# A change to a kernel

A Trainium2 kernel in Tile. Each change is traced through the code before it is run; then its result is given, and at the end why.

## The inputs

From the reference program:

~~~python
D_MODEL = 1024
BATCH = 1
SEQ = 1024
DEPTH = 1
GM_WIDTH = D_MODEL
GM_GROUPS = 8
GM_GROUP_DIM = GM_WIDTH // GM_GROUPS
GM_CHUNK = 128
SSM_D_INNER = 2 * D_MODEL
SSM_HEAD_DIM = 64
SSM_HEADS = SSM_D_INNER // SSM_HEAD_DIM
SSM_GROUPS = 8
SSM_HEADS_PER_GROUP = SSM_HEADS // SSM_GROUPS
SSM_STATE = 128
SSM_CONV = 4
SSM_CHUNK = 128
SSM_CONV_DIM = SSM_D_INNER + 2 * SSM_GROUPS * SSM_STATE
N_BRANCH = 2
SPLITS = (
    GM_WIDTH,
    2 * GM_WIDTH,
    3 * GM_WIDTH,
    3 * GM_WIDTH + SSM_D_INNER,
    3 * GM_WIDTH + SSM_D_INNER + SSM_CONV_DIM,
    3 * GM_WIDTH + SSM_D_INNER + SSM_CONV_DIM + SSM_HEADS,
    3 * GM_WIDTH + SSM_D_INNER + SSM_CONV_DIM + SSM_HEADS + D_MODEL,
)
N_IN = 3 * GM_WIDTH + SSM_D_INNER + SSM_CONV_DIM + SSM_HEADS + N_BRANCH * D_MODEL
EPS = 1e-6
kernel_name = "hybrid_gmlp_ssd_gated_merge"
_drawn_inputs = setup_inputs
def setup_inputs(seed: int = 0) -> dict:
    key = jax.random.key(seed)
    ks = jax.random.split(key, 24)
    nrm = jax.random.normal
    L, D = DEPTH, D_MODEL
    dt0 = jnp.exp(jax.random.uniform(ks[10], (L, SSM_HEADS), minval=np.log(1e-3), maxval=np.log(1e-1)))
    return {
        "x": nrm(ks[0], (BATCH, SEQ, D), jnp.float32),
        "c": nrm(ks[1], (BATCH, D), jnp.float32),
        "ada_w": nrm(ks[2], (L, D, 3 * D), jnp.float32) * D ** -0.5,
        "ada_b": 0.01 * nrm(ks[3], (L, 3 * D), jnp.float32),
        "norm_w": 1.0 + 0.1 * nrm(ks[4], (L, D), jnp.float32),
        "w_in": nrm(ks[5], (L, D, N_IN), jnp.float32) * D ** -0.5,
        "gm_ln_w": 1.0 + 0.1 * nrm(ks[6], (L, GM_WIDTH), jnp.float32),
        "gm_ln_b": 0.01 * nrm(ks[7], (L, GM_WIDTH), jnp.float32),
        "gm_ws": nrm(ks[8], (L, GM_GROUPS, GM_CHUNK, GM_CHUNK), jnp.float32) * GM_CHUNK ** -0.5,
        "gm_bs": 1.0 + 0.1 * nrm(ks[9], (L, GM_GROUPS, GM_CHUNK), jnp.float32),
        "conv_w": nrm(ks[11], (L, SSM_CONV, SSM_CONV_DIM), jnp.float32) * SSM_CONV ** -0.5,
        "conv_b": 0.01 * nrm(ks[12], (L, SSM_CONV_DIM), jnp.float32),
        "dt_bias": dt0 + jnp.log(-jnp.expm1(-dt0)),
        "a_log": jnp.log(jax.random.uniform(ks[13], (L, SSM_HEADS), minval=1.0, maxval=16.0)),
        "d_skip": 1.0 + 0.1 * nrm(ks[14], (L, SSM_HEADS), jnp.float32),
        "ssm_norm_w": 1.0 + 0.1 * nrm(ks[15], (L, SSM_D_INNER), jnp.float32),
        "w_proj_a": nrm(ks[16], (L, GM_WIDTH, D), jnp.float32) * GM_WIDTH ** -0.5,
        "w_proj_b": nrm(ks[17], (L, SSM_D_INNER, D), jnp.float32) * SSM_D_INNER ** -0.5,
        "w_out": nrm(ks[18], (L, D, D), jnp.float32) * D ** -0.5,
        "final_norm_w": 1.0 + 0.1 * nrm(ks[19], (D,), jnp.float32),
    }
def setup_inputs(seed=0):
    import zlib
    import numpy as np
    out = dict(_drawn_inputs(seed))
    spreads = {}
    factors = {'ada_b': 5.493,
     'gm_ln_w': 3.422,
     'gm_ln_b': 39.527,
     'conv_b': 24.003,
     'd_skip': 20.294,
     'gm_bs': 2.72}
    for name, (base, spread) in spreads.items():
        noise = np.random.default_rng([zlib.crc32(name.encode()), seed]).standard_normal(out[name].shape)
        drawn = base * np.exp(spread * noise) if base else spread * noise
        out[name] = __import__('jax').numpy.asarray(drawn.astype(out[name].dtype))
    for name, factor in factors.items():
        out[name] = (out[name] * factor).astype(out[name].dtype)
    return out
~~~

## The kernel

This version passes the check below. Parts that the changes do not touch are left out, as marked.

~~~python
from contextlib import ExitStack
import concourse.bass as bass
import concourse.tile as tile
from concourse import mybir
from concourse._compat import with_exitstack
from concourse.masks import make_identity
F32 = mybir.dt.float32
F32R = mybir.dt.float32r
I32 = mybir.dt.int32
AF = mybir.ActivationFunctionType
ALU = mybir.AluOpType
PSUM = bass.MemoryType.PSUM
# ... lines 13 to 18 left out
NG = 8
HPG = 4
# ... lines 21 to 35 left out
):
# ... lines 37 to 83 left out
    def rsqrt(dst, v, tmp):
        V.tensor_scalar(dst.bitcast(I32), v.bitcast(I32), -0.5, float(0x5F3759DF),
                        op0=ALU.mult, op1=ALU.add)
        for _ in range(3):
# ... lines 88 to 108 left out
    hpool = tc.tile_pool(name="hpool", bufs=1, reuse_waits="tile")
# ... lines 110 to 112 left out
    for nm in BN:
        bop[nm] = [[hp.tile([P, 512], F32R, name=f"{nm}{v}{k}", tag=f"{nm}{v}{k}") for k in range(4)] for v in "hl"]
    KS = (0, 4, 1, 5, 2, 6, 3, 7)
# ... lines 116 to 119 left out
    def ax(name, tag="pm"):
        return psum0.tile([P, 512], F32, name=name, tag=tag, bufs=2 if tag == "px" else 1)
# ... lines 122 to 134 left out
    with tc.tile_pool(name="p0", bufs=1, reuse_waits="tile") as p0:
        pxs = {(0, 0): ax("px0_0", "px")}
# ... lines 137 to 156 left out
        at = 0
# ... lines 158 to 190 left out
        def warm(n):
            for _ in range(n):
# ... lines 193 to 221 left out
        def transposes(n, h):
            k = KS[n]
            px = pxs[n, h] if n + h == 0 else ax(f"px{n}_{h}", "px")
            for i in range(4):
                tp(px[:, i * P : (i + 1) * P], xt[4 * h + i][:, k * P : (k + 1) * P], ident)
            pxs[n, h] = px
        def rows_of_h(n, h):
            k, md, px = KS[n], mds[n], pxs[n, h]
# ... lines 230 to 238 left out
            if n + h:
                for t in (hh, hf):
                    pin(A.activation(t, px, AF.Identity, scale=md[:, 1:2], bias=md[:, 0:1]))
            else:
                pin(V.tensor_scalar(hf, px, md[:, 1:2], md[:, 0:1], op0=ALU.mult, op1=ALU.add))
# ... lines 244 to 313 left out
        for _ in range(6):
# ... lines 315 to 323 left out
        for _ in range(2):
# ... lines 325 to 330 left out
        for _ in start:
# ... lines 332 to 337 left out
                transposes(n, b)
                if n % 2 == 0:
                    dt_products(k)
                modulation(n)
                if n % 2:
                    t_sum(k, 2)
                    t_sum(k, 3)
                rows_of_h(n, a)
                if n % 2 == 0:
                    t_sum(k, 0)
                rows_of_h(n, b)
                if n % 2:
                    t_part(k, "t3")
                    t_part(k, "t2")
                else:
                    t_sum(k, 1)
            if n == 2:
                return {
                    4: lambda: (transposes(1, 1), rows_of_h(1, 1), matvec(n)),
                    8: lambda: (transposes(n, a), second()),
                }
            return {2: lambda: (matvec(n), transposes(n, a)), 7: second}
        def between(n, at):
            if n == KT - 1 and at == 6:
                dt_products(3)
            elif at == 2 and n > 1:
                k = (n - 2) // 2
                if n % 2:
                    t_part(k, "t4")
                else:
                    t_part(k, "t1")
        for n in range(1, KT):
            todo = prepare(n + 1) if n + 1 < KT else {}
            for at, _ in enumerate(first_products(n), 1):
                if at == 1 and n + 2 < KT:
                    load_aw(n + 2)
                    load_w0(n + 2)
                if at in todo:
                    todo[at]()
                if at == 2 and n < KT - 1:
                    split_w0(n + 1)
                between(n, at)
    wpool = tc.tile_pool(name="wpool", bufs=1, reuse_waits="tile")
    wp = wpool.__enter__()
    wspool = tc.tile_pool(name="wspool", bufs=1, reuse_waits="tile")
    wsp = wspool.__enter__()
    gmpool = tc.tile_pool(name="gmpool", bufs=1, side="right", reuse_waits="tile")
    gm = gmpool.__enter__()
    gxpool = tc.tile_pool(name="gxpool", bufs=1, side="right", reuse_waits="tile")
    gx = gxpool.__enter__()
    def first_gate(i):
        sg = wide(f"sg{i}")
        for h in range(2):
            A.activation(sg[:, h * 512 : (h + 1) * 512], accs[i][h], AF.Tanh, scale=0.5)
        later(2 + i, store, th_d[i * P : (i + 1) * P, :], sg)
    def small_parameters():
        load(dtb, dt_bias.to_broadcast([P, NH]))
        load(abc, a_log.to_broadcast([P, NH]))
        load(dsk, d_skip.to_broadcast([P, NH]))
        pkb = wide("pkb").rearrange("p (i q) -> p i q", q=P)
        G.memset(pkb[:, 0], 0.0)
        at = 0
        for src, n in [(conv_b, 32), (ssm_norm_w, 16), (gm_ln_w, 8), (gm_ln_b, 8)]:
            load(pkb[at : at + n, 0], src[0].rearrange("(r q) -> r q", q=P))
            at += n
        load(pkb[:, 1], conv_w[0].rearrange("k (i q) -> (k i) q", q=P))
        later(4, small_parameters2, pkb)
    def small_parameters2(pkb):
        pp = bank("pp1")
        for i in range(2):
            tp(pp[:, i * P : (i + 1) * P], pkb[:, i], ident)
        for i in range(2):
            V.tensor_copy((par2, cwt)[i], pp[:, i * P : (i + 1) * P])
        for hh in range(2):
            part = slice(hh * HD, (hh + 1) * HD)
            V.tensor_copy(dskt[part, :], dsk.rearrange("p (i h) -> p i h", h=2)[part, :, hh])
    def first_dt():
        dtt = wide("dtt")[:, 0:512]
        pin(V.tensor_copy(dtt, pd))
        later(2, store, dt_d, dtt)
# ... lines 418 to 424 stand in the diff
    slot = [0]
    def later(delay, f, *a):
        tasks.append((slot[0] + delay, f, a))
    def run_tasks():
        slot[0] += 1
        due = [t for t in tasks if t[0] <= slot[0]]
        for t in due:
            tasks.remove(t)
            t[1](*t[2])
    def wt(name, tag, bufs, dt=F32R):
        return (wsp if tag == "ws" else wp).tile([P, 512], dt, name=name, tag=tag, bufs=bufs)
    def pair_weights(name, c1, c2):
        a = {}
        for nm, col, k0 in (("11", c1, 0), ("21", c2, 0), ("22", c2, 4), ("12", c1, 4)):
            a[nm] = t = wt(f"a{nm}{name}", "ws", 8, F32)
            load(t.rearrange("p (k c) -> p k c", k=4),
                 w_in[k0 * P : (k0 + 4) * P, col : col + P].rearrange("(k p) c -> p k c", p=P))
        s1, s2, s4 = (wt(f"s{i}{name}", "ws", 8, F32) for i in (1, 2, 4))
        s3 = a["21"]
        parts = {"p1": a["11"], "p5": s1, "p6": s2, "p3": s4, "p2": a["12"], "p7": s3, "p4": a["22"]}
        ops = {}
        def parts_of(*nms):
            for nm in nms:
                if nm not in ops:
                    ops[nm] = wt(f"{nm}{name}h", "wh", 8), wt(f"{nm}{name}l", "wl", 8)
                (hi, lo), t = ops[nm], parts[nm]
                A.copy(hi, t)
                V.tensor_sub(lo, t, f32(hi))
        V.tensor_add(s1, s3, a["22"])
        V.tensor_sub(s2, s1, a["11"])
        V.tensor_sub(s4, a["12"], s2)
        V.tensor_sub(s3, a["11"], s3)
        parts_of("p1", "p5", "p6", "p3", "p2", "p7", "p4")
        return ops
    def product(ps, l, bn, first=True):
        (lh, ll), (rh, rl) = l, bop[bn]
        for n, (lw, r) in enumerate(((lh, rh), (lh, rl), (ll, rh))):
            for k in range(4):
                pin(PE.matmul(ps, lw[:, k * P : (k + 1) * P], r[k], start=first and n + k == 0,
                              stop=n == 2 and k == 3, skip_group_check=not first))
        run_tasks()
    pending, pairs_done = [], []
    def pair(name, ops, done1, done2, after=None, whole=False):
        keep = pin if name in first_c1 and not p2r else lambda i: i
        after = after or (lambda n: None)
        def out(f, *a):
            with tc.high_priority():
                keep(f(*a))
        def p2():
            pz = bank(f"z{name}")
            product(pz, ops["p2"], "b21")
            out(V.tensor_add, c1[:, 0:512], c1[:, 0:512], pz)
        px = psum.tile([P, 512], F32, name=f"x{name}", tag="px", bufs=2)
        product(px, ops["p1"], "b11")
        c1 = first_c1.pop(name) if name in first_c1 else wide(f"c1{name}")
        out(A.copy, c1[:, 0:512], px)
        after(0)
        py = bank(f"y{name}")
        product(py, ops["p5"], "t1")
        c2 = wide(f"c2{name}") if p2r else None
        p5 = c2[:, 512:1024] if p2r else gm.tile([P, 512], F32, name=f"p5{name}", tag="p5")
        out(A.copy, p5, py)
        after(1)
        if pending:
            pending.pop()()
        product(px, ops["p6"], "t2", False)
        out(A.copy, c1[:, 512:1024], px)
        after(2)
        product(py, ops["p3"], "b22", False)
        out(V.tensor_add, c1[:, 512:1024], c1[:, 512:1024], py)
        after(3)
        if not whole:
            p2()
            after(4)
            done1(c1)
        product(px, ops["p7"], "t3", False)
        c2 = c2 or wide(f"c2{name}")
        if p2r:
            out(V.tensor_add, c2[:, 512:1024], p5, px)
        else:
            out(A.copy, c2[:, 512:1024], px)
# ... lines 506 to 510 left out
        def p4():
            product(px, ops["p4"], "t4", False)
            out(A.copy, c2[:, 0:512], px)
# ... lines 514 to 530 left out
    def dt_part1a(dtt, sm1, sm2):
# ... lines 532 to 536 left out
        pt = bank("pdtt")
# ... lines 538 to 572 left out
    def dt_part2(dth, adt):
        n = NCH * NH
        pa = bank("pacs")
# ... lines 576 to 583 left out
    def dt_part3():
        act = wide("act")[0:NH, :]
        for q in range(2):
            pt = bank(f"pact{q}")
# ... lines 588 to 601 left out
    def mix_weights2(wsn):
        nonlocal wst
        wst = gx.tile([P, NG, P], F32, name="wst", tag="wst")
        for q in range(2):
            pw = bank(f"pw{q}")
# ... lines 607 to 618 left out
    def mix_weights4(one, hi, lo):
        for q in range(2):
            pr = bank(f"prs{q}")
# ... lines 622 to 645 left out
    def gate_part3(gb, one, hi, lo):
        for n in range(2):
            pg = bank(f"pg{n}")
            ns = slice(n * 512, (n + 1) * 512)
            for m, t in enumerate((hi, lo)):
                mm(pg, one, t[:, ns], m == 0, m == 1)
            V.tensor_add(gb[:, ns], pg, gb[:, ns])
# ... lines 653 to 683 left out
    def wb_load(i):
        k, j = halves_b[i]
        wbr[i] = raw = pre.tile([P, 4, 2 * P], F32, name=f"wbr{i}", tag="wbr")
        for k0, t in ((k, raw[:, 0:4:3]), (k + KT, raw[:, 1:3])):
            load(t, w_proj_b[k0 * P : (k0 + 1) * P, :].rearrange("p (b j c) -> p j b c", b=2, j=2)[:, j])
    def wb_parts(i, name, at, n, t):
        hl = pre.tile([P, n, 2, 2 * P], F32R, name=f"{name}{at}_{i}", tag=name)
# ... lines 691 to 699 left out
    def wb_sums(i):
        raw = wbr.pop(i)
# ... lines 702 to 708 left out
    def v_block():
        V_OPS = (("p1", "b11", "x"), ("p5", "t1", "y"), ("p6", "t2", "x"), ("p3", "b22", "y"), ("p7", "t3", "x"),
                 ("p2", "b21", "y"), ("p4", "t4", "x"))
        units = [(nm, k) for nm, _, _ in V_OPS for k in range(4)]
        kept, wops, pair_of = {}, {}, {}
        early = 6
        def quadrant(nm, k):
            r, c = {"11": (0, 0), "21": (0, 1), "22": (4, 1), "12": (4, 0)}[nm]
            w = wt(f"av{nm}_{k}", "ws", 8, F32)
# ... lines 718 to 724 left out
        def operands(u):
            nm, k = units[u]
            q = pair_of.pop(u)
# ... lines 728 to 735 left out
            elif nm == "p3":
                t = kept.pop(k)
# ... lines 738 to 746 left out
        live, loaded = [0], [0]
        def ahead():
            while loaded[0] < len(units) and live[0] + (2 if units[loaded[0]][0] in ("p5", "p7") else 1) <= 8:
# ... lines 750 to 759 left out
        ps = {"x": [psum.tile([P, 512], F32, name=f"vx{j}", tag="px", bufs=2) for j in range(2)]}
        ps["x"] += [bank(f"vx{j}") for j in (2, 3)]
# ... lines 762 to 774 left out
        def emptied(nm):
            with tc.high_priority():
# ... lines 777 to 789 left out
        for u, (nm, k) in enumerate(units):
            _, bn, pn = V_OPS[u // 4]
            if u == 4:
                ps["y"] = [bank(f"vy{j}") for j in range(4)]
# ... lines 794 to 799 left out
            for i, n, j in at:
                (bh, bl), (wh, wl) = (bop[bn][v][units[i][1]] for v in range(2)), wops[i]
# ... lines 802 to 804 left out
            if u:
                wops.pop(u)
# ... lines 807 to 814 left out
            if k == 3:
                emptied(nm)
                if nm == "p3":
                    ps["y"] = [bank(f"vz{j}") for j in range(4)]
# ... lines 819 to 832 left out
    def mix(g):
        vn = vns.pop(g)
        ya = wide(f"ya{g}")
        gs = slice(g * P, (g + 1) * P)
        for q in range(2):
            pm = bank(f"mix{g}_{q}")
            for i in range(4):
                ch = 4 * q + i
                mm(pm[:, i * P : (i + 1) * P], vn[:, ch * P : (ch + 1) * P], wst[:, g, :])
            V.scalar_tensor_tensor(
                ya[:, q * 512 : (q + 1) * 512].rearrange("p (a b) -> p a b", a=4),
                pm.rearrange("p (a b) -> p a b", a=4), lnw[:, g : g + 1],
                bsb[:, gs].unsqueeze(1).to_broadcast([P, 4, P]), op0=ALU.mult, op1=ALU.add)
        vns[g] = ya
    def zg_done(g):
        def done(cz):
            A.activation(cz, cz, AF.Silu)
            V.tensor_mul(vns[g], cz, vns[g])
        return done
    def u_done(g):
        def done(cu):
            A.activation(cu, cu, AF.Gelu_apprx_tanh)
            V.tensor_mul(cu, cu, vns[g])
            store(ya_d[g], cu)
        return done
    def conv_done(i, g, r):
        def done(cc):
            ac = wide(f"ac{i}")
            A.activation(ac, cc, AF.Identity, scale=conv_wt[:, 3, i : i + 1], bias=conv_bt[:, i : i + 1])
            for s in (1, 2, 3):
                V.scalar_tensor_tensor(ac[:, s:], cc[:, : S - s], conv_wt[:, 3 - s, i : i + 1], ac[:, s:],
                                       op0=ALU.mult, op1=ALU.add)
            A.activation(ac, ac, AF.Silu)
            store(s_d[g][:, :, r, :], ac.rearrange("p (s t) -> p s t", s=4))
        return done
    def z_done(g, j):
        def done(cz):
            A.activation(cz, cz, AF.Silu)
            store(s_d[g][:, :, 4 + j, :], cz.rearrange("p (s t) -> p s t", s=4))
        return done
    def gate_done(i):
        def done(cg):
            A.activation(cg, cg, AF.Tanh, scale=0.5)
            store(th_d[i * P : (i + 1) * P, :], cg)
        return done
    def gcol(i):
        return (COL_GA if i < 8 else COL_GB) + (i % 8) * P
    jobs = []
    convs = []
    for g in range(NG):
        convs.append((f"cb{g}", COL_XBC + (24 + g) * P, COL_XBC + (16 + g) * P,
                      conv_done(24 + g, g, 0), conv_done(16 + g, g, 1), None))
        convs.append((f"x{g}", COL_XBC + 2 * g * P, COL_XBC + (2 * g + 1) * P,
                      conv_done(2 * g, g, 2), conv_done(2 * g + 1, g, 3), None))
    light = []
    for g in range(NG):
        light.append((f"z{g}", COL_Z + 2 * g * P, COL_Z + (2 * g + 1) * P, z_done(g, 0), z_done(g, 1), None))
    gpairs = []
    for i in range(2, 16, 2):
        gpairs.append((f"g{i}", gcol(i), gcol(i + 1), gate_done(i), gate_done(i + 1), None))
    for g in range(NG):
        jobs.append(convs.pop(0))
        jobs.append((f"uz{g}", COL_ZG + g * P, COL_U + g * P, zg_done(g), u_done(g), g))
    light = [p for q in zip(light, gpairs[:5] + [None] * 3) for p in q if p]
    while convs:
        jobs.append(convs.pop(0))
        for _ in range(1 if len(convs) in (1, 4, 7) else 2):
            jobs.append(light.pop(0))
    tail = gpairs[5:]
    def fac(t, g, s):
        return t.rearrange("p (c h) -> p c h", h=NH)[:, 2 * s : 2 * s + 2, HPG * g : HPG * (g + 1)]
    NSET = 5
    nstep = [0]
    work, last, posts = [], {}, []
    def link(key, f):
        if key in last:
            with tc.issue_after(last[key]):
                i = f()
        else:
            i = f()
        last[key] = i.ins
        return i
    def beside_step():
        for w in work:
            if w[0] <= slot[0]:
                work.remove(w)
                w[1](*w[2:])
# ... lines 920 to 926 stand in the diff
            nstep[0] += 1
            pool, b = (p2r, 2) if n < 2 else (p2q, NSET - 2)
            dcy = pool.tile([P, HPG, 2, P], F32, name=f"dcy{nm}", tag="dcy", bufs=b)
            load(dcy.rearrange("p h i l -> p (h i l)"),
                 acs_d[g, s].rearrange("h t -> (h t)").unsqueeze(0).to_broadcast([P, HPG * 256]))
            sl = pool.tile([P, 6, 256], F32, name=f"sl{nm}", tag="sl", bufs=b)
            load(sl, s_d[g][:, s])
            if n < 2:
                ea = p2r.tile([P, 2, 256], F32, name=f"ea{nm}", tag="ea", bufs=2)
            else:
                ea = turn(ea_r, f"ea{nm}", F32).rearrange("p (j t) -> p j t", j=2)
            self.pre[s] = (sl, dcy, ea)
        def mask(self, s):
            sl, dcy, ea = self.pre[s]
            for hh in range(2):
                link("A", lambda: A.activation(ea[hh * HD : (hh + 1) * HD],
                                               dcy.rearrange("p (j e) i l -> p e j (i l)", e=2)[hh * HD : (hh + 1) * HD, hh],
                                               AF.Exp))
            d8 = dcy.rearrange("p h i l -> p (h i) l")
            link("G", lambda: G.affine_select(out=d8, in_=d8, compare_op=ALU.is_ge, fill=-1e30, base=0,
                                pattern=[[0, 2 * HPG], [1, P]], channel_multiplier=-1))
        def decay(self, s):
            dcy, sub = self.pre[s][1], fac(nacs, self.g, s)
            for i in range(2):
                for h in range(HPG):
                    link("A", lambda: A.activation(dcy[:, h, i, :], dcy[:, h, i, :], AF.Exp,
                                                   bias=sub[:, i, h : h + 1]))
        def prep(self, s):
            g, nm = self.g, f"{self.g}_{s}"
            sl, dcy, ea = self.pre[s]
            px, pc = bank(f"px{nm}"), bank(f"pc{nm}")
            for i in range(2):
                tsl = slice(i * P, (i + 1) * P)
                mm(pc[:, i * P : (i + 1) * P], sl[:, 1, tsl], sl[:, 0, tsl])
                tp(pc[:, 256 + i * P : 256 + (i + 1) * P], sl[:, 1, tsl], ident)
                tp(px[:, i * 256 : i * 256 + P], sl[:, 2, tsl], ident)
                tp(px[:, i * 256 + P : i * 256 + 256], sl[:, 3, tsl], ident)
            x4 = px.rearrange("p (i h w) -> p i h w", i=2, h=HPG)
            xs = []
            d3 = dcy.rearrange("p h i l -> p h (i l)")
            link("V", lambda: V.tensor_tensor(d3, d3, pc[:, 0:256].unsqueeze(1).to_broadcast([P, HPG, 256]), op=ALU.mult))
            for v, f in (("xd", dthq), ("xe", dde)):
                t = p2x.tile([P, 512], F32, name=f"{v}{nm}", tag=v, bufs=3)
                link("V", lambda: V.tensor_tensor(t.rearrange("p (i h w) -> p i h w", i=2, h=HPG), x4,
                                    fac(f, g, s).unsqueeze(3).to_broadcast([P, 2, HPG, HD]), op=ALU.mult))
                xs.append(t)
# ... lines 973 to 990 stand in the diff
            for i in range(2 if two else 1):
                mm(sp[:, i * 256 : (i + 1) * 256], bn[:, i * P : (i + 1) * P], xe[:, i * 256 : (i + 1) * 256])
            self.add_state(s, 0, sp)
            if two:
                self.mul_state(s, 1)
            y1 = turn(y1_r, f"y1{nm}", F32).rearrange("p (j t) -> p j t", j=2)
            for j in range(2):
                link("V", lambda: V.scalar_tensor_tensor(y1[:, j], sl[:, 2 + j], dskt[:, 2 * g + j : 2 * g + j + 1],
                                           yi[:, j * 256 : (j + 1) * 256], op0=ALU.mult, op1=ALU.add))
            self.y[s] = y1
            if two:
                self.add_state(s, 1, sp)
        def mul_state(self, s, i):
            n = order.index((self.g, s))
            self.next = (st1[n % 2], st2[n % 3])[i]
            if self.st is not None:
                v3 = lambda t: t.rearrange("p (h w) -> p h w", h=HPG)
                link("G", lambda: G.tensor_mul(v3(self.next), v3(self.st),
                                 fac(cd, self.g, s)[:, i].unsqueeze(2).to_broadcast([P, HPG, HD])))
        def add_state(self, s, i, sp):
            if self.st is None:
                self.mul_state(s, i)
                link("V", lambda: V.tensor_copy(self.next, sp[:, 0:256]))
            else:
                link("V", lambda: V.tensor_add(self.next, self.next, sp[:, i * 256 : (i + 1) * 256]))
            self.st = self.next
            self.sts.append(self.st)
        def back(self, s):
            sl = self.pre[s][0]
            yn = bank(f"yn{self.g}_{s}")
            for i in range(2):
                if self.sts[i] is not None:
                    for j in range(2):
                        mm(yn[:, j * 256 + i * P : j * 256 + (i + 1) * P], self.sts[i][:, j * P : (j + 1) * P],
                           sl[:, 0, i * P : (i + 1) * P])
            self.evacuate(s, self.y.pop(s), yn)
            if s % 2:
                self.post(s // 2)
        def evacuate(self, s, y1, yn):
            g, nm = self.g, f"{self.g}_{s}"
            sl, ea = self.pre[s][0], self.pre[s][5]
            if s % 2 == 0:
                self.yz[s // 2] = p2r.tile([P, 2, 512], F32, name=f"yz{nm}", tag="w4", bufs=4)
            yz = self.yz[s // 2][:, :, (s % 2) * 256 : (s % 2 + 1) * 256]
            m = turn(ym_r, f"ym{nm}", F32).rearrange("p (j t) -> p j t", j=2)
            t0 = 0 if s else P
            link("V", lambda: V.tensor_tensor(m[:, :, t0:], yn.rearrange("p (j l) -> p j l", j=2)[:, :, t0:], ea[:, :, t0:],
                                op=ALU.mult))
            link("G", lambda: G.tensor_add(y1[:, :, t0:], y1[:, :, t0:], m[:, :, t0:]))
            link("G", lambda: G.tensor_mul(yz, y1, sl[:, 4:6]))
        def post(self, q):
            g = self.g
            for j in range(2):
                store(yb_d[2 * g + j][:, q * 512 : (q + 1) * 512], self.yz[q][:, j])
            yz = self.yz[q]
            if g < NG - 2 or q == 0:
                later(8, self.squares, q, [yz[:, j] for j in range(2)])
            else:
                later(3, self.late_squares)
        def late_squares(self):
            self.late = [turn(r, f"lq{self.g}{j}", F32) for j, r in enumerate((ym_r, y1_r))]
            for j in range(2):
                link("A", lambda: A.activation(self.late[j], self.yz[1][:, j], AF.Square))
            later(1, self.late_sum)
        def late_sum(self):
            link("G", lambda: G.tensor_add(self.late[0], self.late[0], self.late[1]))
        def squares(self, q, sq):
            for j in range(2):
                link("A", lambda: A.activation(sq[j], sq[j], AF.Square))
            work.append((slot[0] + 3, self.sum, q, sq))
        def sum(self, q, sq):
            link("G", lambda: G.tensor_add(sq[0], sq[0], sq[1]))
            later(2, posts.append, (self, q, sq[:1]))
        def post2(self, q, sq):
            g = self.g
            late = g >= NG - 2 and q
            pq, row = rows_bank[0](f"pq{g}_{q}"), (cwt, tri)[g % 2]
            for i in range(4):
                mm(pq[32 * i : 32 * i + 32, 0:P], ones[:, 0:32], sq[0][:, i * P : (i + 1) * P])
            keep = pin if late else lambda i: i
            with tc.high_priority():
                keep(V.tensor_scalar(row, pq[:, 0:P], 1.0 / 256, EPS, op0=ALU.mult, op1=ALU.add))
            keep((nc.gpsimd if late else nc.scalar).dma_start(ms_d[g][:, q * 512 : (q + 1) * 512].rearrange("o (i p) -> (o i) p", p=P),
                                     row[0:P:32, :]))
            if q == 1 and not late:
                later(3, self.post3)
# ... lines 1077 to 1091 left out
    groups = [Group(g) for g in range(NG)]
    rows_bank = [bank]
    order = [(2 * r + j, s) for r in range(NG // 2) for s in range(4) for j in range(2)]
    done_f, done_m, done_d = [0], [0], [0]
    def fetch(n):
        while done_f[0] < min(n, len(order)):
            g, s = order[done_f[0]]
            groups[g].fetch(s)
            done_f[0] += 1
    def masks(n):
        while done_m[0] < min(n, len(order)):
            g, s = order[done_m[0]]
            groups[g].mask(s)
            done_m[0] += 1
    def decays(n):
        while done_d[0] < min(n, len(order)):
            g, s = order[done_d[0]]
            groups[g].decay(s)
            done_d[0] += 1
    def start_ssd():
        fetch(2)
        for n in range(2):
            later(3 + 5 * n, masks, n + 1)
            later(4 + 5 * n, decays, n + 1)
            g, s = order[n]
            later(13 + n, groups[g].prep, s)
# ... lines 1118 to 1127 left out
    def take(name, tag=None, dt=F32R):
        return hp.tile([P, 512], dt, name=name, tag=tag or room.pop(0))
    def ring(n):
        return [room.pop(0) for _ in range(n)], [0]
    def turn(r, name, dt=F32R):
        tags, at = r
        at[0] += 1
        return take(name, tags[(at[0] - 1) % len(tags)], dt)
    def ya_load(k):
        ya_tags[k] = tags = [room.pop(0) for _ in range(4)]
# ... lines 1138 to 1148 left out
    def wa_load(dd):
        war[dd] = []
        for i in range(2):
            wr = turn(war_r[0], f"wa{dd}_{i}", F32)
# ... lines 1153 to 1155 left out
    def wa_block(dd):
        was[dd] = []
        for i, wr in enumerate(war.pop(dd)):
            wh, wl = turn(wah_r[0], f"wah{dd}_{i}"), turn(wal_r[0], f"wal{dd}_{i}")
# ... lines 1160 to 1165 left out
    def beside(n):
# ... lines 1167 to 1169 left out
        elif n == 1:
# ... lines 1171 to 1173 left out
            more = [room.pop(0) for _ in range(2)]
# ... lines 1175 to 1186 left out
    held = []
    NPRE = 16
    pre = None
    p2r = ps1 = psum = None
# ... lines 1191 to 1193 left out
        ps1 = tc.tile_pool(name="ps1", bufs=1, space=PSUM, reuse_waits="tile")
# ... lines 1195 to 1197 left out
    for n, (name, _, _, d1, d2, g) in enumerate(todo):
        if n == 0:
            later(5, stats)
        if n == NPRE:
            gxpool.__exit__(None, None, None)
            prepool = tc.tile_pool(name="prepool", bufs=1, side="right", reuse_waits="tile")
            pre = prepool.__enter__()
# ... lines 1205 to 1209 left out
        if n == len(jobs):
            while tasks:
# ... lines 1212 to 1215 left out
            p2rpool = tc.tile_pool(name="p2r", bufs=1, side="right", reuse_waits="tile")
# ... lines 1217 to 1222 left out
            wspool.__exit__(None, None, None)
            p2xpool = tc.tile_pool(name="p2x", bufs=1, side="right", reuse_waits="tile")
            p2x = p2xpool.__enter__()
            start_ssd()
        if g is not None:
            later(1 if g else 3, mix, g)
            if g + 1 < NG:
                later(7, mix_load, g + 1)
        if n + 1 == len(todo):
            pair(name, ops, lambda t: held.append((d1, t)), lambda t: held.append((d2, t)), beside, True)
        else:
            pair(name, ops, d1, d2, None, n == len(jobs) - 1)
        ops = nxt
    wpool.__exit__(None, None, None)
    p2qpool = tc.tile_pool(name="p2q", bufs=1, side="right", reuse_waits="tile")
    p2q = p2qpool.__enter__()
    def proj_a():
        for dd in range(KT):
            if dd + 2 < KT:
                wa_load(dd + 2)
            ths, pms = [], []
            for h in range(2):
                th = turn(tha_r, f"tha{dd}_{h}", F32)
                load(th, th_d[dd * P : (dd + 1) * P, h * 512 : (h + 1) * 512])
                ths.append(th)
                pms.append(bank(f"pma{dd}_{h}"))
            for k in range(KT):
                wh, wl = was[dd][k // 4]
                yh, yl = yas[k]
                ks = slice(k % 4 * P, (k % 4 + 1) * P)
                for n, (lw, r) in enumerate(((wh, yh), (wh, yl), (wl, yh))):
                    for h in range(2):
                        mm(pms[h], lw[:, ks], r[h], k + n == 0, k == KT - 1 and n == 2)
                    yield
                if k == 1 and dd + 1 < KT:
                    wa_block(dd + 1)
                elif k == (3 if dd else 5) and dd + 1 < KT:
                    wa_lows(dd + 1)
            keep = pin if dd == KT - 1 else lambda i: i
            for h in range(2):
                keep(V.scalar_tensor_tensor(ths[h], ths[h], 1.0, pms[h], op0=ALU.add, op1=ALU.mult))
            for h in range(2):
                keep(nc.scalar.dma_start(mt_d[dd][:, h * 512 : (h + 1) * 512], ths[h]))
    for r in (war_r, wah_r, wal_r):
        r[0][0].extend(room.pop(0) for _ in range(2))
    tha_r, ea_r, y1_r, ym_r = (ring(c) for c in (4, 3, 2, 2))
    st_tag = room.pop(0)
    st = take("st", st_tag, F32)
    st1 = [st[:, 0:256], st[:, 256:512]]
    st2 = [pool.tile([P, 256], F32, name=f"st2{i}", tag=f"st{i}") for i, pool in enumerate((p2x, p2q, p2q))]
    fetch(4)
    wa_load(1)
    fetch(5)
    while tasks:
        run_tasks()
    pairs_done.append("")
    for k in (6, 7):
        ya_operand(k)
    masks(3)
    decays(3)
    for f, t in held:
        f(t)
    masks(4)
    fill = proj_a()
    left = [3 * KT * KT]
    def draw(n):
        for _ in range(n):
            left[0] -= next(fill, 1) is None
    def item(f, s):
        with tc.high_priority():
            f(s)
        run_tasks()
    def ahead_of(n):
        with tc.high_priority():
            decays(n + 3)
            if n + 1 < len(order) and order[n + 1][1]:
                groups[order[n + 1][0]].mul_state(order[n + 1][1], 0)
            for _ in range(1 if n < 29 else 2):
                beside_step()
            masks(n + 4)
# ... lines 1303 to 1331 stand in the diff
        return [psb.tile([P, 512], F32, name=f"{name}{j}", tag=f"b{c}{j}") for j in range(4)]
    big_r = [0]
    def big(name, dt=F32):
        pool, tag, b = ((p2r, "dcy", 2), (p2q, "dcy", 3), (p2q, "dcy", 3), (p2q, "dcy", 3), (p2r, "w4", 4),
                        (p2r, "w4", 4), (p2r, "dcy", 2), (p2r, "w4", 4), (p2r, "w4", 4))[big_r[0] % 9]
        big_r[0] += 1
        return pool.tile([P, S], dt, name=name, tag=tag, bufs=b)
    tags_of = {}
    def slot_tile(name, dt=F32):
        tag = room.pop(0)
        t = hp.tile([P, 512], dt, name=name, tag=tag)
        tags_of[name] = tag
        return t
    def give(name):
        room.append(tags_of.pop(name))
    n_gate = [0]
    def gate_slot(name):
        n_gate[0] += 1
        pool, tag, b = ((p2x, "xd", 3), (p2x, "xe", 3), (p2r, "ea", 2), (p2x, "xd", 3), (p2x, "xe", 3), (p2x, "xd", 3),
                        (p2x, "xe", 3), (p2r, "ea", 2))[n_gate[0] % 8]
        return pool.tile([P, 512], F32, name=name, tag=tag, bufs=b)
    first, rest = room[:3], room[10:21]
    del room[10:21], room[:3]
    rb_r, bh_r, bl_r = (([first[n]] + [rest.pop(0) for _ in range(c)], [0]) for n, c in enumerate((3, 4, 4)))
    yt, rbs = {}, {}
    def y_load(n, h):
        hs = slice(h * 512, (h + 1) * 512)
        if n % 2 == 0:
            rbs[n // 2, h] = rb = turn(rb_r, f"rb{n}_{h}", F32)
            load(rb, rs_d[n // 2][:, hs].to_broadcast([P, 512]))
        yt[n, h] = t = slot_tile(f"yn{n}_{h}")
        load(t, yb_d[n][:, hs])
    def y_norm(n, h):
        t = yt[n, h]
        V.scalar_tensor_tensor(t, t, snw[:, n : n + 1], rbs[n // 2, h], op0=ALU.mult, op1=ALU.mult)
    units = [(nm, k) for nm in ("p1", "p3", "p6", "p5", "p7", "p2", "p4") for k in range(KT)]
    aops, bops, raws = {}, {}, {}
    fresh = {"p1": (0, 0), "p3": (KT, 1), "p6": (0, 1), "p2": (KT, 0)}
    def loads(u):
        nm, k = units[u]
        if nm in fresh:
            n, h = fresh[nm]
            y_load(n + k, h)
        aops[u] = t = big(f"{nm}a{k}", F32R).rearrange("p (v c) -> p v c", v=2)
        if nm in WB:
            load(f32(t), wb_d[k][:, WB[nm]])
        else:
            raws[u] = raw = gate_slot(f"{nm}r{k}") if nm == "p1" else slot_tile(f"{nm}r{k}")
            n = k if nm == "p1" else KT + k
            load(raw, w_proj_b[n * P : (n + 1) * P, 0:512])
    def operands(u):
        nm, k = units[u]
        if nm in fresh:
            n, h = fresh[nm]
            y_norm(n + k, h)
        b11, b12 = yt[k, 0], yt.get((k, 1))
        b21, b22 = yt.get((KT + k, 0)), yt.get((KT + k, 1))
        t = {"p1": b11, "p2": b21, "p5": b12, "p3": b22, "p6": b22, "p7": b11, "p4": b21}[nm]
        if nm == "p6":
            V.tensor_sub(b22, b22, b12)
        elif nm == "p5":
            V.tensor_sub(b12, b12, b11)
        elif nm == "p7":
            V.tensor_sub(b11, b22, b11)
        hi, lo = turn(bh_r, f"{nm}bh{k}"), turn(bl_r, f"{nm}bl{k}")
        keep = pin if u < 4 else lambda i: i
        keep(A.copy(hi, t))
        keep(V.tensor_sub(lo, t, f32(hi)))
        bops[u] = hi, lo
        if nm == "p3":
            V.tensor_add(b22, b22, b11)
        if nm not in WB:
            a, raw = aops[u], raws.pop(u)
            keep(A.copy(a[:, 0], raw))
            keep(V.tensor_sub(a[:, 1], raw, f32(a[:, 0])))
        if nm == "p5":
            give(f"yn{k}_1")
        elif nm == "p7":
            give(f"yn{k}_0")
        elif nm == "p2":
# ... lines 1412 to 1416 left out
    def multiply(u, ps):
        nm, k = units[u]
        first = nm in ("p1", "p5", "p2", "p3")
        a, (bh, bl) = aops.pop(u), bops.pop(u)
# ... lines 1421 to 1426 left out
    def gate_load(b, h):
        hs = slice(h * 512, (h + 1) * 512)
        th, ma = gate_slot(f"tg{b}_{h}"), gate_slot(f"ma{b}_{h}")
# ... lines 1430 to 1433 left out
    def place(name):
        if not places and m_sl:
            pool, b = m_sl.pop(0)
            t = pool.tile([P, 3, 512], F32R, name=f"m{name}", tag="sl", bufs=b)
            places.extend(t[:, i] for i in range(3))
        return (places.pop(0), None) if places else (slot_tile(name, F32R), name)
# ... lines 1440 to 1447 left out
    def split(nm, j, last=True):
        t, name = raw.pop((nm, j)) if last else raw[nm, j]
# ... lines 1450 to 1456 left out
    def merged(b, h, c, name):
        th, ma = gates.pop((b, h))
# ... lines 1459 to 1462 left out
        nm = (("a11", "a21"), ("a12", "a22"))[b // 4][h]
# ... lines 1464 to 1468 left out
        elif nm == "a11":
            split(nm, j, False)
            raw["s3", j] = raw.pop(("a21", j))
            s3 = raw["s3", j][0]
            V.tensor_sub(s3, dst, s3)
            raw["s2", j] = raw.pop(("a11", j))
# ... lines 1475 to 1483 left out
    def wo_split(nm, j):
        hi, t = place(f"wh{nm}{j}"), wor.pop((nm, j))
# ... lines 1486 to 1498 left out
    draw(left[0] - 8)
    groups[6].post2(1, groups[6].late[:1])
    for u in range(LOAD):
# ... lines 1502 to 1504 left out
        if u == 3:
            draw(left[0] - 3)
            groups[7].post2(1, groups[7].late[:1])
    draw(left[0] + 1)
    room.extend(tag for k in (KT - 2, KT - 1) for tag in ya_tags[k])
    for tags, _ in (war_r[0], wah_r[0], wal_r[0], tha_r):
# ... lines 1511 to 1519 left out
    for u, (nm, k) in enumerate(units):
# ... lines 1521 to 1529 left out
        if nm == "p1" and k == 2:
            for tags, _ in (y1_r, ym_r):
                room.extend(tags)
        if nm == "p1" and k in (1, 4):
            for late in groups[NG - 2 :]:
                late.post4() if k == 4 else late.post3()
            if k == 1:
                for late in groups[NG - 2 :]:
# ... lines 1538 to 1546 left out
        if nm in ("p7", "p2", "p4") and k % 2 == (nm != "p4"):
            merged(*more.pop(0))
        if k == KT - 1:
            for j in range(4):
                with tc.high_priority():
                    if nm in ("p1", "p3", "p5"):
                        t = slot_tile(f"{nm}_{j}")
# ... lines 1554 to 1570 left out
    def inv_root(n, w):
# ... lines 1572 to 1576 left out
        for _ in range(3):
# ... lines 1578 to 1581 left out
    def out_products(ps, nm, bn, j, t, cs, first):
        tsl = slice(t * P, (t + 1) * P)
        (ah, al), (bh, bl) = opa[nm, j], [p[0] for p in opb[bn, j]]
# ... lines 1585 to 1587 left out
    def used(nm, bn, j):
        for p in freed.pop((nm, j)) + opb.pop((bn, j)):
            leave(p)
    def collect(t, c, ps, done):
        cs = slice(c * 512, (c + 1) * 512)
        r = rows[t]
        with tc.high_priority():
# ... lines 1595 to 1622 left out
    for nm, bn, pn, first, t0, c, done in PRODUCTS:
# ... lines 1624 to 1637 left out
        if nm == "a11":
            for j in range(4):
                for t in range(4):
                    out_products(ps[t], nm, bn, j, t, whole, first)
                used(nm, bn, j)
# ... lines 1643 to 1650 left out
        for t in range(4):
            for j in range(4):
                out_products(ps[t], nm, bn, j, t, whole, first)
                if t == 3:
                    used(nm, bn, j)
# ... lines 1656 to 1659 left out
            if nm == "s4":
                with ExitStack() as behind:
                    if t == 3:
                        behind.enter_context(tc.issue_after(last["split"]))
# ... lines 1664 to 1726 left out
~~~

## The check

Each version is built for the chip and then run in the instruction-level simulator with its race detector on. The run must end, and the outputs must be finite and agree with the reference within bounds. A version can fail by a data race, a semaphore race, a deadlock, NaN or inf, wrong values, a read of memory that it has not written, or a refusal by the build. The simulator fills memory that was never written with NaN and refuses most reads of bytes that still belong to an earlier tile. Tile gives a tile its slot at its first write; tiles of one tag take their slots in the order in which the code first writes them, while other ready work may be reordered; a deadlock over slots is found when the kernel is built.

## Change 1, to the kernel above

~~~diff
--- before.py
+++ after.py
@@ -418,7 +418,7 @@
     def bank(name):
         if pairs_done:
             pairs_done.append(name)
-            if len(pairs_done) % 4 == 2:
+            if name[:2] in ("px", "pc"):
                 return psum.tile([P, 512], F32, name=name, tag="px", bufs=2)
         return psum.tile([P, 512], F32, name=name, tag="bk", bufs=6)
     tasks = []
@@ -920,7 +920,7 @@
                 return
     class Group:
         def __init__(self, g):
-            self.g, self.pre, self.st, self.yz, self.y = g, {}, None, {}, {}
+            self.g, self.pre, self.st, self.yz, self.y, self.yi = g, {}, None, {}, {}, {}
         def fetch(self, s):
             g, nm = self.g, f"{self.g}_{s}"
             n = nstep[0] % NSET
@@ -973,18 +973,18 @@
             bn = p2x.tile([P, 256], F32, name=f"bn{nm}", tag="bn", bufs=3)
             link("A", lambda: A.copy(bn, pc[:, 256:512]))
             self.pre[s] = (sl, dcy, bn, xs[0], xs[1], ea)
-        def front(self, s):
-            g, nm = self.g, f"{self.g}_{s}"
-            sl, dcy, bn, xd, xe, ea = self.pre[s]
-            yi = bank(f"yi{nm}")
+        def inner(self, s):
+            dcy, xd = self.pre[s][1], self.pre[s][3]
+            self.yi[s] = yi = bank(f"yi{self.g}_{s}")
             for i in range(2):
                 for h in range(HPG):
                     j, hh = h // 2, h % 2
                     mm(yi[hh * HD : (hh + 1) * HD, j * 256 + i * P : j * 256 + (i + 1) * P],
                        xd[:, i * 256 + h * HD : i * 256 + (h + 1) * HD], dcy[:, h, i, :])
-            while posts:
-                p, q, sq = posts.pop(0)
-                p.post2(q, sq)
+        def front(self, s):
+            g, nm = self.g, f"{self.g}_{s}"
+            sl, _, bn, _, xe, _ = self.pre[s]
+            yi = self.yi.pop(s)
             sp = bank(f"sp{nm}")
             two = s < NCH // 2 - 1
             self.sts = [self.st]
@@ -1303,29 +1303,43 @@
     def step(n, *fs):
         for f in fs:
             item(getattr(groups[order[n][0]], f), order[n][1])
-    draw(6)
-    for n in range(2):
-        step(n, "front")
-        ahead_of(n)
-        draw(10)
-    for n in range(len(order)):
-        if n > 1:
-            step(n, "front")
-            ahead_of(n)
-            draw(6 if n == 2 else 4 + n % 2)
+    def strips():
+        while posts:
+            p, q, sq = posts.pop(0)
+            p.post2(q, sq)
+    def inners(*ns):
+        with tc.high_priority():
+            for n in ns:
+                groups[order[n][0]].inner(order[n][1])
+            strips()
+    def behind(n):
         step(n, "back")
         if n == 1:
             draw(4)
         if n + 2 < len(order):
             step(n + 2, "prep")
         fetch(n + 6)
+    draw(6)
+    for n in range(2):
+        inners(n)
+        step(n, "front")
+        ahead_of(n)
+        draw(10)
+    for n in range(2):
+        behind(n)
+    for n in range(2, len(order)):
+        if n % 2 == 0:
+            draw(3)
+            inners(n, n + 1)
+        step(n, "front")
+        ahead_of(n)
+        draw(4 if n % 2 else 3 if n == 2 else 2)
+        behind(n)
     while tasks or work or posts:
         draw(2)
         run_tasks()
         beside_step()
-        while posts:
-            p, q, sq = posts.pop(0)
-            p.post2(q, sq)
+        strips()
     room.extend(ea_r[0] + [st_tag])
     room.extend(tag for k in range(KT - 2) for tag in ya_tags[k])
     def banks(name, c):
~~~

### Trace

1. Hunks in order.
 - `bank`: once `pairs_done` is non-empty, the tag follows the name. `px`/`pc` take tag `px` (2 slots), all others take `bk` (6 slots). Before, every fourth call took `px`.
 - `Group.__init__`: new dict `self.yi`.
 - `front` is split: `inner` allocates `yi`, issues its eight matmuls and stores it. `front` pops `yi` and no longer drains `posts`.
 - Driver: `strips`, `inners` and `behind` are new. Steps run in pairs from n=2, with `inners(n, n+1)` on even n. Draw counts move.

2. Names and unpacking. `self.pre[s] = (sl, dcy, bn, xs[0], xs[1], ea)`, so `inner` taking `[1]` and `[3]` gets `dcy` and `xd`. `sl, _, bn, _, xe, _` is right for `front`, whose remaining body uses only `sl`, `bn`, `xe`, `yi`, `g` and `nm`. The later `with ExitStack() as behind` rebinds the name only after the last call of `behind(n)`. No printed method is called `yi`.

3. Is the input of the early `inner(n+1)` ready in code? `order` is r, s, j with j fastest, so even n and n+1 are two different groups. At n=2, `inner` for entry 3 needs `prep` of entry 3, emitted by `behind(1)`. At n=16, entry 17 comes from `behind(15)`. At n=30, entry 31 comes from `behind(29)`. `ahead_of(n)` runs `decays(n + 3)`, covering entries up to n+2 before `prep(n+2)`. Entries 0 and 1 are prepared by the `later(13 + n, ...)` tasks, which run ahead of the loop. Every `yi` key is stored before `self.yi.pop(s)`.

4. Slots of `px`. `prep` holds exactly two tiles, `px` and `pc`. All their readers (the V multiply, the `xd`/`xe` products, `A.copy(bn, ...)`) are emitted inside the same `prep`. Before the next `prep`, both are finished in code order, so two slots hold two tiles. Could the last pair's `px` tile still be live? The old rule also sent the first call after `pairs_done.append("")` (length 2) to tag `px`, so that tag was already wanted there. The pair's lines around `p4` are partly left out, but the diff does not change them.

5. Slots of `bk`. Six slots; count tiles live in code order at each first write.
 - Two `pma` tiles are held by the generator.
 - `inners(n, n+1)`: `yi_n` and `yi_{n+1}` make 4. In `strips` each `pq` makes 5 and is read by `V.tensor_scalar` at once, so a second `pq` again makes 5.
 - `front(n)`: `sp_n` makes 5. `y1` then reads `yi_n`, and `add_state` finishes with `sp_n`, leaving 3.
 - `draw`: a change of `dd` emits the reads of the old `pma` pair before the new pair's first write.
 - `back(n)`: `yn_n` makes 4. `front(n+1)`: `sp_{n+1}` makes 4.
 The maximum is 5, below 6.

6. Could first-write order close a cycle? `sp_n` must now follow `yi_{n+1}` in tag order. `yi_{n+1}` waits for `xd_{n+1}` and `dcy_{n+1}`, made by `prep(n+1)`, which the V links put after steps up to n-1 and before `front(n)`. None needs `sp_n`. In the other direction, the release of `yi_{n+1}` (its `y1`) comes after `add_state` of `sp_{n+1}` on the V link. At that moment only two `pma` tiles and `yi_{n+1}` are live, so `sp_{n+1}` has a slot. No cycle forms.

7. SBUF tiles read by `inner`. `xd`, `xe` and `bn` have three buffers. `prep(n+2)` in `behind(n)` writes over entry n-1, whose `inner` and `front` are done in code. Even if entries n and n+1 were still outstanding when n+2 is prepared, only three would be held. `fetch(n + 6)` reaches entry n+5, which takes the set of entry n (mod 5) after `back(n)`. Reading `xd` and `dcy` earlier only shortens their lives.

8. The riskier move is the later draining of `posts`. `post2` reads `sq[0]`, a `yz` tile of tag `w4` with four buffers. A tile posted in `back(n0)` has its slot taken again in `back(n0+6)`. Three `run_tasks` go to each ordinary step: `later(8, squares)` falls after the `prep` item of n0+2. With no other entry ahead of it in `work`, the entry with +3 is picked up in `ahead_of(n0+4)`, and `later(2, posts.append)` then falls at the end of step n0+4.
 Formerly `front(n0+5)` drained a post appended there. Now:
 - n0=2: appended at the end of step 6, no `inners` at 7, drained by `inners(8, 9)`; the reuse is in `back` of step 8, later in code.
 - n0=3: appended at the end of step 7, drained by `inners(8, 9)`; reuse at 9.
 - n0=14: drained at 20, reuse in the back of 20. Where the post is appended at the end of step n0+4, even n0 drains at n0+6 and odd n0 at n0+5, in each case ahead of the reusing `evacuate`.
 So in those cases the readers precede the new tile's write in code, and Tile's release orders them.

9. The last trips. The q=0 posts of groups 6 and 7 come from n0=26 and 27. The first is appended around step 30, too late for `inners(30, 31)`. `while tasks or work or posts` with `strips()` drains both. Nothing later in the loop writes `w4`; the `big` tiles come afterwards. Group 6's `post2(1, ...)` is issued after that loop.

10. Rows. Two `post2` calls may now sit side by side. They use `(cwt, tri)[g % 2]`, and the two groups of a pair have different parity. A later rewrite of the same row waits for its DMA read through Tile's tracking. `later(3, self.post3)` counts from `slot[0]`, which still advances; `inners` does not touch it. Lines of `post3` are left out.

11. PSUM rules. Each `yi` is still a whole bank with eight single-shot matmuls, and matmuls put between go to other banks. The Trainium skill's PSUM page says accumulation bits are cleared per bank and quadrant, so separate tiles do not disturb one another. The open `pma` groups own their banks. No operand, shape or engine changes.

12. Draw totals. Old: 6+20+4+6+131 = 167. New: 30 + 15·3 + 3 + 14·2 + 15·4 = 166. Of 192 yields, 26 remain, and the final loop takes 2 each for about three or four turns, so `draw(left[0] - 8)` still has a positive count. The generator's order is intact.

13. Weighing. The riskiest new access is the `yz` read in `post2` delayed to step n0+6. For the posts counted in step 8 it is closed by `inners(n, n + 1)` standing before `behind(n)`. The bank count peaks at 5 of 6, and tag `px` is exactly filled but drained within each `prep`. No fault is found; the remaining doubt is in left-out lines such as the hand-over to `psb`. The forecast is a pass.

Verdict before the run: it passes the check (chance of passing: 88 in 100).

### Result

The version passed the check. It also gave the right result on a Trainium2 chip.

## Why change 1 passed

A near version deadlocked:

~~~text
DeadlockException: Deadlock detected!
Tile wah6_1_10263 (needed by I-10265, InstTensorCopy from kernel.py::1160) is waiting for a slot of tag 't1h3' of pool 'hpool' (bufs=1); all of that tag's slots are held by wah4_1_9333.
Tile sp4_2_10016 (needed by I-10017, InstMatmult from kernel.py::66) is waiting for a slot of tag 'px' of pool 'ps1' (bufs=2); all of that tag's slots are held by pma4_0_9657, yi4_2_9984.
Tile sl7_0_10076 (needed by I-10077, InstDMACopy from kernel.py::72) is waiting for a slot of tag 'sl' of pool 'p2r' (bufs=2); all of that tag's slots are held by sl4_2_9640, sl5_2_9745.
[cut]
~~~

From that version to this one:

~~~diff
--- before.py
+++ after.py
@@ -419,5 +419,5 @@
         if pairs_done:
             pairs_done.append(name)
-            if len(pairs_done) % 4 == 2:
+            if name[:2] in ("px", "pc"):
                 return psum.tile([P, 512], F32, name=name, tag="px", bufs=2)
         return psum.tile([P, 512], F32, name=name, tag="bk", bufs=6)
~~~

The risk is PSUM slots. `inners(n, n + 1)` keeps two `yi` tiles live across `strips()` and into the first `front`, while the projection holds two `pma` tiles.

The near version still chose tags by `len(pairs_done) % 4 == 2`. At n=20 the calls run yi4_2, yi5_2, two `pq` tiles (posts of n0=14 and 15), then sp4_2: sp4_2 is the fourth call after yi4_2, so both take `px`. The message agrees: sp4_2 waits for `px`, held by pma4_0 and yi4_2. In the code yi4_2 is last read by `y1`, linked on V behind `add_state` of sp4_2. By the draw counts 115 of the 192 yields precede `front` there, and dd=4 ends at yield 120, so pma4_0's last matmuls also come after sp4_2 in code. Why the scheduler could not run them earlier is likely its ordering; no line printed shows it.

Before the change `yi` and `sp` stood in one `front`, with only `posts` between: even at two `pq` tiles they would be three calls apart, so never both `px`.

Now `if name[:2] in ("px", "pc")` gives `px` only to two tiles that `prep` itself reads out. Long-lived tiles share `bk`, where five of six slots are used at most. The rule that slots follow first-write order is the check's.

The trace in hindsight. The forecast was right. Steps 4, 5 and 6 decided it: two short-lived tiles in `px`, at most five in `bk`, no cycle through `sp`. They show that the new rule works; the trace never asked what the old count would do with paired `inners`, and step 13 named the `yz` read instead as the riskiest. For the posts that step 8 counts, that read closes as it recounts.

Step 9 is false in "appended around step 30": steps 30 and 31 have no `prep`, so the post of n0=26 is appended at the run after `front` of step 31; the closing loop's `strips()` still drains it.

Steps 4, 10 and 13 left unseen lines open (`p4`, `post3`, the hand-over to `psb`); the pass settles them for this version.

To carry over. When calls that rotate tiles over tags by a count are regrouped so that tiles live longer, recount which tiles meet in each tag; a tag with two slots deadlocks when both are held by tiles whose last readers can run only after the first write of a third.
